# A change to a kernel

A Trainium2 kernel in raw Bass. Each change is traced through the code before it is run; then its result is given, and at the end why.

## The inputs

From the reference program:

~~~python
D_MODEL = 1024
BATCH = 1
SEQ = 512
DEPTH = 2
N_EVEN = (DEPTH + 1) // 2
N_ODD = DEPTH // 2
HEAD_DIM = 64
D_CONV_A = D_MODEL // 2
N_FOX_HEADS = (D_MODEL // 2) // HEAD_DIM
D_FOX = N_FOX_HEADS * HEAD_DIM
SHORT_CONV_WIDTH = 3
CONFORMER_CONV_WIDTH = 31
BLOCK_Q = 128
_FF_RAW = -(-8 * D_MODEL // 3)
D_FF = -(-_FF_RAW // 256) * 256
RMS_EPS = 1e-6
LN_EPS = 1e-5
OFF_GB = 0
OFF_GC = OFF_GB + D_CONV_A
OFF_XA = OFF_GC + D_CONV_A
OFF_Q = OFF_XA + D_CONV_A
OFF_K = OFF_Q + D_FOX
OFF_V = OFF_K + D_FOX
OFF_F = OFF_V + D_FOX
D_IN_EVEN = OFF_F + N_FOX_HEADS
N_A_LAYERS = DEPTH // 2
N_B_LAYERS = DEPTH - N_A_LAYERS
HG_EXPAND = 128
HG_HEADS = D_MODEL // HG_EXPAND
HG_DV = D_MODEL // HG_HEADS
HG_CHUNK = 32
ATT_HEAD_DIM = 64
ATT_Q_HEADS = D_MODEL // ATT_HEAD_DIM
ATT_KV_HEADS = 2
ATT_GROUP = ATT_Q_HEADS // ATT_KV_HEADS
WINDOW = 128
D_FF_2 = 2816
CONV_WIDTH = 3
EPS = 1e-6
F32 = jnp.float32
_drawn_inputs = setup_inputs
def setup_inputs(seed=0):
    out = dict(first_inputs(seed))
    for name, value in second_inputs(seed + 1).items():
        if name != "x":
            out[name + "_2"] = value
    return out
def setup_inputs(seed=0):
    import zlib
    import numpy as np
    out = dict(_drawn_inputs(seed))
    spreads = {}
    factors = {'b_pw1': 4.04,
     'ln_b': 4.315,
     'hg_norm_2': 6.962,
     'hg_lb_logits_2': 8.0,
     'hg_out_norm_2': 8.0,
     'kv_norm_2': 8.0,
     'attn_norm_2': 8.0,
     'attn_sinks_2': 8.0,
     'ffn_norm_2': 5.213,
     'ffn_conv_b_2': 8.0,
     'final_norm_2': 2.837}
    for name, (base, spread) in spreads.items():
        noise = np.random.default_rng([zlib.crc32(name.encode()), seed]).standard_normal(out[name].shape)
        drawn = base * np.exp(spread * noise) if base else spread * noise
        out[name] = __import__('jax').numpy.asarray(drawn.astype(out[name].dtype))
    for name, factor in factors.items():
        out[name] = (out[name] * factor).astype(out[name].dtype)
    return out
~~~

## The kernel

This version passes the check below. Parts that the changes do not touch are left out, as marked.

~~~python
from contextlib import ExitStack
import concourse.bass as bass
from concourse import mybir
F32 = mybir.dt.float32
F32R = mybir.dt.float32r
U32 = mybir.dt.uint32
ALU = mybir.AluOpType
ACT = mybir.ActivationFunctionType
AX_X = mybir.AxisListType.X
P = 128
T = 512
D = 1024
KC = D // P
TT = T // P
FF = 2816
FC = FF // P
FOX_HEADS, FOX_DIM = 8, 64
HG_HEADS = 8
SWA_HEADS, SWA_DIM, WINDOW = 16, 64, 128
SHORT_TAPS, LONG_TAPS, FFN_TAPS = 3, 31, 3
RMS_EPS, LN_EPS = 1e-6, 1e-5
LOW_ROW = 32
NEVER = -1e30
LEVELS = (1, 2, 4, 8, 16, 32, 64)
RING = 4
AHEAD = 3
# ... lines 27 to 32 stand in the diff
    ("a_q", 4), ("a_k", 4), ("a_v", 4), ("a_conv", 12), ("a_out", 8), ("a_ffn_in", 2 * FC), ("a_ffn_out", FC),
    ("b_in", 16), ("b_out", 8), ("b_ffn_in", 2 * FC), ("b_ffn_out", FC),
    ("c_fq", 16), ("c_i", 8), ("c_g", 8), ("c_out", 8), ("c_ffn_in", 2 * FC), ("c_ffn_out", FC),
    ("d_kv", 2), ("d_q", 8), ("d_out", 8), ("d_ffn_in", 2 * FC), ("d_ffn_out", FC),
)
def starts(parts):
    at, out = 0, {}
    for name, n in parts:
        out[name] = at
        at += n
    return out, at
SLOT, N_SLOTS = starts(SLOT_PARTS)
VEC_PARTS = (
# ... lines 46 to 48 left out
    ("hg_norm", KC), ("lb_logits", 2 * KC), ("hg_out_norm", 1), ("kv_norm", KC), ("attn_norm", KC),
# ... lines 50 to 53 left out
STATS = ("a_pre", "a_post", "a_fpre", "a_fpost", "b_pre", "b_post", "b_fpre", "b_fpost",
         "c_pre", "c_fpre", "d_pre", "d_fpre", "final")
DIRECT = ("b_var", "c_head")
ORDER = STATS[:5] + ("b_var",) + STATS[5:9] + ("c_head",) + STATS[9:]
SQ, _ = starts([(s, KC) for s in ORDER])
LATE = ("a_post", "a_fpost", "b_post", "b_fpost", "final")
ACC, _ = starts([(s, KC - 2 if s in LATE else KC - 1) for s in STATS])
POST, _ = starts([(s, DVE_NORMS) for s in LATE[:4]])
SUM, _ = starts([(s, 1) for s in STATS])
USED, _ = starts([(s, KC) for s in DIRECT])
RS, _ = starts([(s, HG_HEADS if s == "c_head" else 1) for s in ORDER])
# ... lines 65 to 71 stand in the diff
FULL, _ = starts([(s, 6) for s in "abcd"])
HID, _ = starts([(s, FC) for s in "abcd"])
CONVG, _ = starts([(s, 2 * FC) for s in "cd"])
def tap_order(chunks, per_slot):
    items, done, at, made = [], {}, 0, 0
# ... lines 77 to 94 left out
    while tap(KC):
        pass
    for c in PE_CHUNKS:
        last = ("slot", 2 * c + 3) if c < KC - 1 else ("gated", c)
        items.insert(items.index(last) + 4, ("low", c))
    return items, done
def build(nc, weights, vectors, squares, select_d, masks_d, x_t, out_t):
    with ExitStack() as ctx:
        def sb(name, shape, dt, where=ctx):
            return where.enter_context(nc.sbuf_tensor(name, shape, dt))
        def sem(name):
            return ctx.enter_context(nc.semaphore(name))
# ... lines 107 to 109 left out
        u_hi = sb("u_hi", [P, KC, T], F32R)
        u_lo = sb("u_lo", [P, KC, T], F32R)
        with ExitStack() as landing:
            raw = sb("raw", [P, RING, D], F32, landing)
        w_lo = sb("w_lo", [P, RING, D], F32R)
        w_hi = sb("w_hi", [P, RING, D], F32R)
        sq = sb("sq", [P, 2, T], F32)
        ut = sb("ut", [P, 2, T], F32)
        acc = sb("acc", [P, T], F32)
        rs = sb("rs", [P, T], F32)
        vec = sb("vec", [P, N_VEC], F32)
        identity = sb("identity", [P, P], F32)
        ident = identity[:, :]
# ... lines 123 to 125 left out
        rs_tok = sb("rs_tok", [P, TT], F32)
        eps = sb("eps", [P, 2], F32)
# ... lines 128 to 162 left out
        with ExitStack() as hgrn:
# ... lines 164 to 168 left out
            cf = sb("cf", [P, HG_HEADS, T], F32, hgrn)
            cv = sb("cv", [P, TT, D], F32, hgrn)
            cg = sb("cg", [P, KC, T], F32, hgrn)
            ca = sb("ca", [P, 4, T], F32, hgrn)
# ... lines 173 to 176 left out
        with ExitStack() as swa:
            dq = sb("dq", [P, KC, T], F32, swa)
            dk = sb("dk", [P, 2, T], F32, swa)
            dv = sb("dv", [P, TT, P], F32, swa)
# ... lines 181 to 189 left out
        bank = [ctx.enter_context(nc.psum_tensor(f"bank{i}", [P, T], F32)) for i in range(8)]
        STAT, TOK_STAT = bank[4], bank[5]
        raw_landed = [sem(f"raw_landed{j}") for j in range(RING)]
        hi_ready, w_ready, slot_done = sem("hi_ready"), sem("w_ready"), sem("slot_done")
        x_landed = [sem(f"x_landed{c}") for c in range(KC)]
        gain_landed, vec_landed, consts_landed, mask_landed, dist_landed = (sem(n) for n in (
            "gain_landed", "vec_landed", "consts_landed", "mask_landed", "dist_landed"))
        acc_ready, sum_full, scaled_ready, t2_ready = sem("acc_ready"), sem("sum_full"), sem("scaled_ready"), sem("t2_ready")
        wf_ready, wt_ready, zh_ready, zl_ready, dg_ready, dg_used, tap_full, tap_evac = (sem(n) for n in (
            "wf_ready", "wt_ready", "zh_ready", "zl_ready", "dg_ready", "dg_used", "tap_full", "tap_evac"))
        consts_made = sem("consts_made")
        sq_ready, sq_used, rs_ln, rs_ready = sem("sq_ready"), sem("sq_used"), sem("rs_ln"), sem("rs_ready")
        ut_ready, uh_ready, u_ready = sem("ut_ready"), sem("uh_ready"), sem("u_ready")
        made_ready, normed_0, normed, h_ready = (sem(n) for n in ("made_ready", "normed_0", "normed", "h_ready"))
        out_full = sem("out_full")
        gate_ready, ht_ready, hh_ready, hid_ready = sem("gate_ready"), sem("ht_ready"), sem("hh_ready"), sem("hid_ready")
        gconv0_ready, gconv_ready = sem("gconv0_ready"), sem("gconv_ready")
        scaled_out, y_ready, yp_ready, y_stored = (sem(n) for n in ("scaled_out", "y_ready", "yp_ready", "y_stored"))
        a_evac, f_full, f_read, f_exp, f_ln, logf, c_ready = (sem(n) for n in (
            "a_evac", "f_full", "f_read", "f_exp", "f_ln", "logf", "c_ready"))
        gc_evac, gc_ready, z_ready, sconv = sem("gc_evac"), sem("gc_ready"), sem("z_ready"), sem("sconv")
        qk_evac, qkh_ready, qkl_ready, f_evac, c_high, c_low, zeroed, rounded = (sem(n) for n in ("qk_evac", "qkh_ready", "qkl_ready", "f_evac", "c_high", "c_low", "zeroed", "rounded"))
        tok_full, tok_ln, tok_ready = sem("tok_full"), sem("tok_ln"), sem("tok_ready")
        scores_ready, max_ready, exp_ready, inv_ready, p_ready = (sem(n) for n in (
            "scores_ready", "max_ready", "exp_ready", "inv_ready", "p_ready"))
        pt_full, pt_ready, o_ready, oh_ready, ol_ready = (sem(n) for n in (
            "pt_full", "pt_ready", "o_ready", "oh_ready", "ol_ready"))
        b_evac, b_sig, bz_ready, taps, pool_taps, pool_prod, pool_bias, mean_full, mean_ready, xc_ready, yn_ready = (sem(n) for n in (
            "b_evac", "b_sig", "bz_ready", "taps", "pool_taps", "pool_prod", "pool_bias", "mean_full", "mean_ready", "xc_ready", "yn_ready"))
        lb_step, c_evac, c_sig, c_qkf, i_evac, g_evac, g_ready = (sem(n) for n in (
# ... lines 220 to 226 stand in the diff
            "dpt_full", "dpt_ready", "do_ready", "doh_ready", "dol_ready"))
        def col(name, i=0, n=1):
            return vec[:, VEC[name] + i:VEC[name] + i + n]
        def window_bank(n, e):
# ... lines 231 to 234 left out
        def pre_gain(split, c):
            name, at = {"a_pre": ("mix_pre", 0), "b_pre": ("mix_pre", KC), "c_pre": ("hg_norm", 0), "d_kv": ("kv_norm", 0),
                        "d_q": ("attn_norm", 0), "a_fpre": ("ffn_pre", 0), "b_fpre": ("ffn_pre", KC),
                        "c_fpre": ("ffn_norm_2", 0), "d_fpre": ("ffn_norm_2", KC)}[split]
            return col(name, at + c)
# ... lines 240 to 247 left out
        def ffn_full(eng, l, n):
# ... lines 249 to 251 left out
            else:
                eng.wait_ge(slot_done, SLOT[f"{l}_ffn_out"] + HALF * (half + 1))
# ... lines 254 to 256 left out
        def _(sp):
            def load(s, j, n):
                sp.dma_start(raw[:, j, :], weights[n]).then_inc(raw_landed[j], 16)
# ... lines 260 to 273 left out
            with sp.Fori(1, N_SLOTS // RING) as i:
                for j in range(RING):
                    sp.wait_ge(slot_done, RING * (i - 1) + j + 1)
                    sp.dma_start(raw[:, j, :], weights[bass.ds(RING * i + j, 1)].rearrange("o p n -> p (o n)"))\
                      .then_inc(raw_landed[j], 16)
            for n in range(N_SLOTS - N_SLOTS % RING, N_SLOTS):
                sp.wait_ge(slot_done, n - RING + 1)
# ... lines 281 to 289 left out
        def _(pool):
            def low_part(s, j):
                pool.wait_ge(hi_ready, s + 1)
                pool.tensor_tensor(w_lo[:, j, :], raw[:, j, :], w_hi[:, j, :].bitcast(F32), ALU.subtract)\
                    .then_inc(w_ready, 1)
            def low_parts(a, b):
                if b - a >= RING:
                    with pool.Fori(0, (b - a) // RING) as i:
                        for n in range(RING):
                            low_part(RING * i + a + n, (a + n) % RING)
                for s in range(b - (b - a) % RING, b):
                    low_part(s, s % RING)
            def norm_output(stat):
                pool.wait_ge(rs_ready, RS[stat] + 1)
                pool.wait_ge(made_ready, MADE[f"{stat[0]}_{'ffn' if 'f' in stat else 'mix'}"] + KC)
                for c in range(DVE_NORMS, KC):
                    pool.tensor_tensor(m[:, c, :], m[:, c, :], rs[:, :], ALU.mult).then_inc(normed, 1)
            def conv_tap(c, tap):
                w = col("w_dw", tap * KC + c).to_broadcast([P, T])
# ... lines 309 to 311 left out
                    pool.tensor_tensor(by[:, c, :], bz[:, c, 0:T], w, ALU.mult).then_inc(pool_taps, 1)
                    return
                after(pool, pool_taps, n if tap > 1 else 0)
                pool.tensor_tensor(bprod[:, :], bz[:, c, tap:tap + T], w, ALU.mult).then_inc(pool_prod, 1)
# ... lines 316 to 322 stand in the diff
            low_parts(SLOT["b_in"] + AHEAD - 1, SLOT["b_in"] + AHEAD)
            for item in POOL_ITEMS:
                if item[0] == "slot":
                    s = SLOT["b_in"] + AHEAD + item[1]
                    low_part(s, s % RING)
                elif item[0] == "tap":
                    conv_tap(item[1], item[2])
            for c in POOL_CHUNKS:
                pool.wait_ge(pool_taps, POOL_DONE[c, LONG_TAPS - 1])
                pool.tensor_tensor(by[:, c, :], by[:, c, :], col("b_dw", c).to_broadcast([P, T]), ALU.add).then_inc(pool_bias, 1)
            low_parts(SLOT["b_out"] + AHEAD, SLOT["b_ffn_in"] + AHEAD - 1)
            norm_output("b_post")
            low_parts(SLOT["b_ffn_in"] + AHEAD - 1, SLOT["c_fq"] + AHEAD - 1)
            norm_output("b_fpost")
            low_parts(SLOT["c_fq"] + AHEAD - 1, N_SLOTS)
            pool.wait_ge(rs_ready, RS["final"] + 1)
            for c in POOL_LAST:
                pool.wait_ge(scaled_out, c + 1)
                pool.tensor_tensor(m[:, c, :], m[:, c, :], rs[:, :], ALU.mult).then_inc(yp_ready, 1)
        @block.tensor
        def _(pe):
            def product(out, wh, wl, xh, xl, start, stop):
                pe.matmul(out, wh, xh, start=start, stop=False)
                pe.matmul(out, wh, xl, start=False, stop=False)
                return pe.matmul(out, wl, xh, start=False, stop=stop)
            def weight(part, j, k, n=P):
                return part[:, j, k * n:(k + 1) * n]
            def chunk(s, i, out, xh, xl, ready=None, ks=range(KC)):
                j = s % RING
                pe.wait_ge(w_ready, s + RING * i + 1)
                for k in ks:
                    if ready:
                        ready(k)
                    last = product(out, weight(w_hi, j, k), weight(w_lo, j, k), xh[:, k, :], xl[:, k, :],
                                   k == 0, k == KC - 1)
                if ks[-1] == KC - 1:
                    last.then_inc(slot_done, 1)
            def two_chunks(s, outs, xh, xl, ready, ready_hi=None):
                pe.wait_ge(w_ready, s + 2)
                for k in range(KC):
                    if k == 0 and ready_hi:
                        ready_hi()
                        for w in (w_hi, w_lo):
                            for e in range(2):
                                pe.matmul(outs[e][:, :], weight(w, (s + e) % RING, 0), xh[:, 0, :], start=w is w_hi, stop=False)
                        ready(0)
                        for e in range(2):
                            pe.matmul(outs[e][:, :], weight(w_hi, (s + e) % RING, 0), xl[:, 0, :], start=False, stop=False)
                        continue
                    ready(k)
                    for e in range(2):
                        j = (s + e) % RING
                        last = product(outs[e][:, :], weight(w_hi, j, k), weight(w_lo, j, k), xh[:, k, :], xl[:, k, :],
                                       k == 0, k == KC - 1)
                        if k == KC - 1:
                            last.then_inc(slot_done, 1)
            def token_major(s, banks, first, final, free=None):
                j = s % RING
                pe.wait_ge(w_ready, s + 1)
                for t in range(TT):
                    if free:
                        free(t)
                    for k in range(2):
                        xs = slice(t * P, (t + 1) * P)
                        kk = 2 * first + k
                        last = product(banks[t][:, :], u_hi[:, kk, xs], u_lo[:, kk, xs],
# ... lines 389 to 391 left out
            def mean_square(name):
# ... lines 393 to 400 left out
                if name in TOK:
                    for t in range(TT):
                        last = pe.matmul(TOK_STAT[:, t:t + 1], acc[:, t * P:(t + 1) * P], ones[:, 0:1], start=True, stop=True)
                    last.then_inc(tok_full, 1)
            def normed_input(name):
                return lambda k: pe.wait_ge(u_ready, SPLIT[name] + k + 1)
# ... lines 407 to 434 left out
            def feed_forward(l):
# ... lines 436 to 450 left out
                def back(half, n, i=0, first=False, final=False):
# ... lines 452 to 456 left out
                    for c in range(4):
                        for kk in range(2):
# ... lines 459 to 462 left out
                            last = product(bank[4 * (1 - half) + c][:, :], *ws, *xs, first and kk == 0, final and kk == 1)
# ... lines 464 to 485 left out
            for k in range(KC):
                wide = [w[:, k, :, :].rearrange("p r n -> p (r n)") for w in (wf_hi, wf_lo)]
                last = product(bank[4][:, :], *wide, u_hi[:, k, :], u_lo[:, k, :], k == 0, k == KC - 1)
# ... lines 489 to 504 left out
            def attend(hd, between):
                r = slice(64 * (hd % 2), 64 * (hd % 2) + 64)
                pe.wait_ge(p_ready, 4 * hd + 4)
                for kt in range(TT):
                    for qb in range(kt, TT):
                        last = pe.transpose(bank[4 + kt][:, qb * P:(qb + 1) * P], ap[:, qb, kt * P:(kt + 1) * P], ident)
# ... lines 511 to 514 left out
                for kt in range(TT):
                    pe.wait_ge(pt_ready, 4 * hd + kt + 1)
                    last = pe.matmul(bank[3][r, kt * P:T], av[:, kt, hd * FOX_DIM:(hd + 1) * FOX_DIM],
# ... lines 518 to 565 left out
            for n, c in enumerate(CONV_ORDER):
# ... lines 567 to 572 left out
                last = pe.matmul(STAT[:, :], ones[:, :], by[:, c, :], start=(n == 0), stop=(n == KC - 1))
# ... lines 574 to 615 left out
            for g in range(2):
                for lv in range(N_LEVEL):
# ... lines 618 to 620 left out
                    for e in range(4):
# ... lines 622 to 629 left out
                        for t in range(TT):
# ... lines 631 to 636 left out
                            last = pe.matmul(out, ck[:, hd, s], queries, start=True, stop=True)
                        last.then_inc(level_full, 1)
# ... lines 639 to 644 left out
                for e in range(4):
# ... lines 646 to 651 left out
                    for t in range(TT):
                        last = pe.matmul(bank[e][:, t * P:(t + 1) * P], cv[:, t, hd * P:(hd + 1) * P],
                                         ca[:, e, t * P:(t + 1) * P], start=(t == 0), stop=False, skip_group_check=True)
                    last.then_inc(pv_part, 1)
                for far in range(2):
                    for e in range(4):
# ... lines 658 to 661 left out
                        if far == 0:
                            for i in range(2):
                                last = pe.matmul(bank[4 + e][:, i * P:(i + 1) * P], ck[:, hd, 2 * i * P:(2 * i + 1) * P],
                                                 cq[:, hd, (2 * i + 1) * P:(2 * i + 2) * P], start=True, stop=True)
                        else:
                            for i in range(2):
                                last = pe.matmul(bank[4 + e][:, 2 * i * P:2 * (i + 1) * P], ck[:, hd, i * P:(i + 1) * P],
                                                 cq[:, hd, 2 * P:4 * P], start=True, stop=True)
                        last.then_inc(far_full, 1)
                    for e in range(4):
                        hd = 4 * g + e
                        pe.wait_ge(far_kept, 8 * g + 4 * far + e + 1)
                        for i in range(2):
                            if far == 0:
                                last = pe.matmul(bank[e][:, (2 * i + 1) * P:(2 * i + 2) * P],
                                                 cv[:, 2 * i, hd * P:(hd + 1) * P], ca[:, e, i * P:(i + 1) * P],
                                                 start=False, stop=False, skip_group_check=True)
                            else:
                                last = pe.matmul(bank[e][:, 2 * P:4 * P], cv[:, i, hd * P:(hd + 1) * P],
                                                 ca[:, e, 2 * i * P:2 * (i + 1) * P], start=False, stop=(i == 1),
                                                 skip_group_check=True)
# ... lines 683 to 704 stand in the diff
                for n in range(TT):
                    lo = 0 if n else P
                    if c == 1:
                        pe.wait_ge(ds_ready, 8)
                    if c >= 2:
                        pe.wait_ge(dpt_ready, 4 * (c - 1))
                    for e in range(2):
                        r = slice(64 * e, 64 * e + 64)
                        last = pe.matmul(window_bank(n, e)[:, lo:],
                                         dq[r, c, n * P:(n + 1) * P], dk[r, kv, (n - 1) * P + lo:(n + 1) * P],
                                         start=True, stop=True)
                    last.then_inc(ds_full, 1)
            def window_transpose(c):
                pe.wait_ge(ds_ready, 8 * min(c + 2, KC))
                for n in range(TT):
                    pe.wait_ge(ds_p, 8 * c + 2 * n + 2)
                    for kt in range(0 if n else 1, 2):
                        for e in range(2):
                            last = pe.transpose(bank[4 + n][:, (2 * kt + e) * P:(2 * kt + e + 1) * P],
                                                ds_[:, c % 2, n, e, kt * P:(kt + 1) * P], ident)
                    last.then_inc(dpt_full, 1)
            def window_values(c):
# ... lines 727 to 730 left out
                for n in range(TT):
                    pe.wait_ge(dpt_ready, 4 * c + n + 1)
                    for e in range(2):
                        first = 0 if n else 1
                        for kt in range(first, 2):
                            last = pe.matmul(o[64 * e:64 * e + 64, n * P:(n + 1) * P],
                                             dv[:, n - 1 + kt, 64 * kv:64 * kv + 64],
                                             dpt[:, n, (2 * kt + e) * P:(2 * kt + e + 1) * P],
# ... lines 739 to 753 stand in the diff
                if c + 1 < KC:
                    pe.wait_ge(d_q_evac, c + 2)
                    window_scores(c + 1)
                if c + 2 < KC:
# ... lines 758 to 761 left out
            def window_ready(k):
                if k in (2, 5):
                    window_transpose(KC - 2 if k == 2 else KC - 1)
                elif k in (3, 6):
# ... lines 766 to 771 left out
        def _(act):
            def log_table(n):
                act.activation(spare[:, n:n + 1], ones[:, 0:1], ACT.Ln)
            def high_part(s, i=0):
                j = s % RING
                act.wait_ge(raw_landed[j], 16 * i + 16 * (s // RING + 1))
                act.activation(w_hi[:, j, :], raw[:, j, :], ACT.Copy).then_inc(hi_ready, 1)
            def slot_over(s, i=0):
                act.wait_ge(slot_done, s + RING * i + 1)
                if s + AHEAD < N_SLOTS:
                    high_part(s + AHEAD, i)
            def square(name, c, src, bias=0.0):
                if c >= 2:
                    if name in DIRECT:
                        act.wait_ge(sq_used, USED[name] + c - 1)
                    else:
                        act.wait_ge(acc_ready, ACC[name] + max(c - 2, 1))
                act.activation(sq[:, c % 2, :], src, ACT.Square, bias=bias).then_inc(sq_ready, 1)
            def root(name, i=0, src=STAT, scale=1.0 / D, e=0, to=rs):
                n = RS[name] + i
# ... lines 792 to 802 stand in the diff
                for c in chunks:
                    act.wait_ge(x_landed[c] if resid is None else h_ready, 16 if resid is None else RESID[resid] + c + 1)
                    square(name, c, h[:, c, :])
            def scaled_input(split, resid, chunks=range(KC)):
                for c in chunks:
                    act.wait_ge(x_landed[c] if resid is None else h_ready, 16 if resid is None else RESID[resid] + c + 1)
                    act.activation(u_hi[:, c, :], h[:, c, :], ACT.Identity, scale=pre_gain(split, c)).then_inc(uh_ready, 1)
            def first_slots(s, stat):
                for n in range(3):
                    slot_over(s + n)
                root(stat)
            def high_of(name, c, dst):
                act.wait_ge(ut_ready, VALUE[name] + c + 1)
                act.activation(dst, ut[:, (VALUE[name] + c) % 2, :], ACT.Copy).then_inc(uh_ready, 1)
            def square_out(part, stat, bias=None):
                for n in range(KC):
                    act.wait_ge(slot_done, SLOT[part] + n + 1)
                    square(stat, n, bank[n % 4][:, :], bias(n) if bias else 0.0)
                    if n < KC - 1:
                        high_part(SLOT[part] + n + AHEAD)
                root(stat)
                high_part(SLOT[part] + KC - 1 + AHEAD)
            def feed_forward(l, second):
                s0, s1 = SLOT[f"{l}_ffn_in"], SLOT[f"{l}_ffn_out"]
                def pair(i, b, over=True):
# ... lines 828 to 831 left out
                    if second is not None:
# ... lines 833 to 835 left out
                        act.activation(gconv[:, b, :], ut[:, b, :], ACT.Identity, bias=one("ffn_conv_b", second * FC),
                                       scale=one("ffn_conv_w", (second * FFN_TAPS + 2) * FC)).then_inc(gconv0_ready, 1)
# ... lines 838 to 993 left out
            for n in range(16):
# ... lines 995 to 998 left out
                if n % 2:
                    act.activation(cq[:, c, :], ut[:, c % 2, :], ACT.Sigmoid).then_inc(c_sig, 1)
                else:
                    act.activation(cf[:, c, :], cf[:, c, :], ACT.Sigmoid).then_inc(c_sig, 1)
            slot_over(SLOT["c_fq"] + 15)
            def value_over(n):
                if n % 4 < 3:
                    slot_over(SLOT["c_i"] + n)
                else:
                    half = slice(512 * (n // 4), 512 * (n // 4) + 512)
                    act.wait_ge(slot_done, SLOT["c_i"] + n + 1)
                    for t in range(TT):
                        act.activation(cv[:, t, half], bank[t][:, :], ACT.Copy, scale=rs_tok[:, t:t + 1]).then_inc(i_evac, 1)
                    slot_over(SLOT["c_i"] + n)
            def gate_over(n):
                slot_over(SLOT["c_g"] + n)
                act.wait_ge(g_evac, n + 1)
                act.activation(cg[:, n, :], cg[:, n, :], ACT.Silu).then_inc(g_ready, 1)
            def head_norm(hd):
                src = bank[2 + hd % 2] if hd < 4 else bank[hd]
                act.wait_ge(sq_used, USED["c_head"] + hd + 1)
                if hd:
                    act.wait_ge(ut_ready, VALUE["c_out"] + hd)
                root("c_head", hd, src, 1.0 / P, to=rs_head)
                high_of("c_out", hd, ccat_hi[:, hd, :])
            for g in range(2):
                for lv in range(8):
                    if g and 1 <= lv <= 4:
                        square("c_head", lv - 1, cf[:, lv - 1, :])
                    (gate_over if g else value_over)(lv)
                    if g and 1 <= lv <= 4:
                        head_norm(lv - 1)
                if g:
                    log_table(8)
                for far in range(2):
                    for e in range(4):
                        w = T if far else 2 * P
# ... lines 1036 to 1050 stand in the diff
            for hd in last_heads:
                high_of("c_out", hd, ccat_hi[:, hd, :])
            def add_over(l):
                for n in range(KC):
                    slot_over(SLOT[f"{l}_out"] + n)
# ... lines 1056 to 1059 left out
            for half in range(2):
                way_back("c", half)
                scaled_input("d_kv", "c_ffn", range(4 * half, 4 * half + 4))
                square_h("d_pre", "c_ffn", range(4 * half, 4 * half + 4))
                last_back("c", half)
            act.dma_start(dist[:, :], squares[:, 2 * P:]).then_inc(dist_landed, 16)
            slot_over(SLOT["d_kv"])
# ... lines 1067 to 1081 stand in the diff
                act.activation(es, es, ACT.Exp).then_inc(ds_sink, 1)
                for n in range(TT):
                    lo = 0 if n else P
                    for e in range(2):
                        i, p = 2 * n + e, ds_[:, c % 2, n, e, lo:]
                        act.activation(p, p, ACT.Exp, bias=nm[:, i:i + 1], accum_out=den[:, i:i + 1]).then_inc(ds_exp, 1)
# ... lines 1088 to 1090 left out
            for c in range(KC):
                for n in range(TT):
# ... lines 1093 to 1095 left out
                    act.activation(dpt[:, n, lo:], bank[4 + n][:, lo:], ACT.Copy).then_inc(dpt_ready, 1)
# ... lines 1097 to 1101 left out
                act.activation(dcat_hi[:, c, :], bank[2 + c % 2][:, :], ACT.Copy).then_inc(doh_ready, 1)
            add_over("d")
            feed_forward("d", 1)
            for half in range(2):
# ... lines 1106 to 1109 left out
                for c in range(4 * half, 4 * half + 4):
                    act.activation(m[:, c, :], h[:, c, :], ACT.Identity, scale=col("final_norm", c)).then_inc(scaled_out, 1)
                last_back("d", half)
        @block.vector
        def _(dve):
            def split_value(name, c, make):
                if c >= 2:
                    dve.wait_ge(u_ready, SPLIT[name] + c - 1)
                make(ut[:, (VALUE[name] + c) % 2, :]).then_inc(ut_ready, 1)
            def low_of(name, c, dst, hi):
                dve.wait_ge(uh_ready, SPLIT[name] + c + 1)
                dve.wait_ge(ut_ready, VALUE[name] + c + 1)
                dve.tensor_tensor(dst, ut[:, (VALUE[name] + c) % 2, :], hi.bitcast(F32), ALU.subtract).then_inc(u_ready, 1)
            def sum_squares(name, chunks=range(1, KC)):
                for c in chunks:
                    dve.wait_ge(sq_ready, SQ[name] + c + 1)
                    if c >= 2:
                        dve.wait_ge(acc_ready, ACC[name] + c - 1)
                    dve.tensor_tensor(acc[:, :], sq[:, 0, :] if c == 1 else acc[:, :], sq[:, c % 2, :], ALU.add).then_inc(acc_ready, 1)
            def scaled_low(split, c):
                dve.wait_ge(uh_ready, SPLIT[split] + c + 1)
                dve.scalar_tensor_tensor(out=u_lo[:, c, :], in0=h[:, c, :], scalar=pre_gain(split, c), in1=u_hi[:, c, :].bitcast(F32),
                                         op0=ALU.mult, op1=ALU.subtract).then_inc(u_ready, 1)
            stat_of = {"a_mix": "a_post", "a_ffn": "a_fpost", "b_mix": "b_post", "b_ffn": "b_fpost"}
            def norm_add(made, gain, at, split, stat):
                def norm(c):
                    dve.tensor_tensor(m[:, c, :], m[:, c, :], rs[:, :], ALU.mult).then_inc(normed_0, 1)
# ... lines 1137 to 1151 left out
                sum_squares(stat)
            def keep_chunk(stat, n, src, bias=None):
                dve.wait_ge(sq_ready, SQ[stat] + n + 1)
                if bias is not None:
                    dve.tensor_scalar(m[:, n, :], src[:, :], bias, None, ALU.add).then_inc(made_ready, 1)
                else:
                    dve.tensor_copy(m[:, n, :], src[:, :]).then_inc(made_ready, 1)
                if 1 <= n < KC - 1:
                    sum_squares(stat, (n,))
            def keep_out(part, stat, bias=None):
                for n in range(KC):
                    dve.wait_ge(slot_done, SLOT[part] + n + 1)
                    keep_chunk(stat, n, bank[n % 4], bias(n) if bias else None)
            def add_out(l):
                for n in range(KC + 1):
                    if n < KC:
                        dve.wait_ge(slot_done, SLOT[f"{l}_out"] + n + 1)
# ... lines 1169 to 1171 left out
                    if n >= 2:
                        sum_squares(f"{l}_fpre", (n - 1,))
            def add_ffn(l, stat, split=None):
                for half in range(2):
                    for n in range(4 * half, 4 * half + 4):
                        src = ffn_full(dve, l, n)
# ... lines 1178 to 1186 stand in the diff
                    return t[:, j, :] if isinstance(i, int) else t[:, bass.ds(j, 1), :].rearrange("p o t -> p (o t)")
                def pair(i, b):
                    j = 2 * i + b
                    scaled = gconv if second is None else ut
                    dve.wait_ge(slot_done, s0 + 2 * j + 1)
# ... lines 1192 to 1195 left out
                    dve.tensor_tensor(scaled[:, b, :], bank[2 * b][:, :], rs[:, :], ALU.mult).then_inc(scaled_ready, 1)
                    if second is not None:
                        dve.wait_ge(gconv0_ready, HID[l] - HID["c"] + j + 1)
                        for tap in (1, 0):
# ... lines 1200 to 1204 left out
                            dve.scalar_tensor_tensor(out=gconv[:, b, back:], in0=ut[:, b, 0:T - back], scalar=w,
                                                     in1=gconv[:, b, back:], op0=ALU.mult, op1=ALU.add).then_inc(gconv_ready, 1)
                    dve.wait_ge(slot_done, s0 + 2 * j + 2)
                    dve.wait_ge(gate_ready, HID[l] + j + 1)
                    dve.tensor_tensor(ut[:, b, :], gconv[:, b, :], bank[2 * b + 1][:, :], ALU.mult).then_inc(ht_ready, 1)
                    dve.wait_ge(ht_ready, HID[l] + j + 1)
                    dve.tensor_tensor(ut[:, b, :], ut[:, b, :], rs[:, :], ALU.mult).then_inc(t2_ready, 1)
                    dve.wait_ge(t2_ready, HID[l] + j + 1)
                    hi, lo = at(hid_hi, j, i), at(hid_lo, j, i)
                    dve.tensor_scalar(hi, ut[:, b, :], 1.0, None, ALU.mult).then_inc(hh_ready, 1)
                    dve.wait_ge(hh_ready, HID[l] + j + 1)
                    dve.tensor_tensor(lo, ut[:, b, :], hi.bitcast(F32), ALU.subtract).then_inc(hid_ready, 1)
# ... lines 1217 to 1221 left out
            def keep_ffn(l, stat):
                for n in range(KC):
                    keep_chunk(stat, n, ffn_full(dve, l, n))
            dve.memset(ones[:, :], 1.0).then_inc(consts_made, 1)
            dve.memset(eps[:, 0:1], RMS_EPS)
# ... lines 1227 to 1232 stand in the diff
            dve.tensor_tensor(wf_lo[:, :, :, :], wf, wf_hi[:, :, :, :].bitcast(F32), ALU.subtract).then_inc(wf_ready, 1)
            dve.wait_ge(rs_ready, RS["a_pre"] + 1)
            def low_qk(n):
                dve.wait_ge(qkh_ready, n + 1)
                hi, lo = (aq_hi, aq_lo) if n < 4 else (ak_hi, ak_lo)
                dve.tensor_tensor(lo[:, n % 4, :], ut[:, n % 2, :], hi[:, n % 4, :].bitcast(F32), ALU.subtract).then_inc(qkl_ready, 1)
            for n in range(8):
                dve.wait_ge(slot_done, n + 1)
                if n >= 2:
                    dve.wait_ge(qkl_ready, n - 1)
                dve.scalar_tensor_tensor(out=ut[:, n % 2, :], in0=bank[n % 4][:, :], scalar=FOX_DIM ** -0.5 if n < 4 else 1.0,
                                         in1=rs[:, :], op0=ALU.mult, op1=ALU.mult).then_inc(qk_evac, 1)
# ... lines 1245 to 1247 left out
            f8 = slice(0, FOX_HEADS)
            dve.wait_ge(f_full, 1)
            dve.tensor_tensor(ap[f8, 0, :], bank[4][f8, :], rs[f8, :], ALU.mult).then_inc(f_evac, 1)
# ... lines 1251 to 1255 left out
            dve.scalar_tensor_tensor(out=ap[f8, 2, :], in0=ap[f8, 0, :], scalar=0.0, in1=ap[f8, 1, :],
                                     op0=ALU.min, op1=ALU.subtract).then_inc(logf, 1)
# ... lines 1258 to 1262 left out
            dve.tensor_tensor(ac2[LOW_ROW:LOW_ROW + FOX_HEADS, :], ac[:, :], ac2[f8, :].bitcast(F32), ALU.subtract).then_inc(c_low, 1)
            nmax, rsum, rinv = small[:, 0:8], small[:, 8:16], small[:, 48:56]
            for hd in range(FOX_HEADS):
# ... lines 1266 to 1277 left out
                for n in range(hd * 12 // 8, (hd + 1) * 12 // 8):
                    c, kind = n // 3, n % 3
                    dve.wait_ge(slot_done, SLOT["a_conv"] + n + 1)
# ... lines 1281 to 1378 left out
            for n in range(17):
# ... lines 1380 to 1390 left out
                if n % 2:
# ... lines 1392 to 1394 left out
                    dve.tensor_scalar(ck[:, c, :], cf[:, c, :], -1.0, 1.0, ALU.mult, ALU.add).then_inc(c_qkf, 1)
# ... lines 1396 to 1400 left out
            def keep_level(g, lv, e):
                dve.wait_ge(level_full, 4 * (8 * g + lv) + e + 1)
                if g and lv == 0:
                    dve.wait_ge(co_full, e + 1)
# ... lines 1405 to 1409 left out
                else:
# ... lines 1411 to 1413 left out
                    kept = ca[:, e, :].rearrange("p (t b two s) -> p t b two s", t=TT, two=2, s=mm)[:, :, :, 1, :]
# ... lines 1415 to 1418 left out
            def products(level, hd, e):
                if level == 0:
                    return cf[:, hd, :]
                return (ct1 if level % 2 else ct2)[:, e, 0:T >> level]
            def decay(g, lv, e):
                hd = 4 * g + e
                if lv == 1:
                    dve.tensor_tensor(cq[:, hd, :], cq[:, hd, :], cf[:, hd, :], ALU.mult).then_inc(upd, 1)
# ... lines 1427 to 1435 left out
                dve.tensor_tensor(q, q, even, ALU.mult).then_inc(upd, 1)
                dve.tensor_tensor(k, k, odd, ALU.mult).then_inc(upd, 1)
                dve.tensor_tensor(products(lv - 1, hd, e), prod[:, :, 0], prod[:, :, 1], ALU.mult).then_inc(upd, 1)
            def gate_evac(n):
# ... lines 1440 to 1449 stand in the diff
                    dst, cg[:, hd, :], rs_head[:, :] if hd < 4 else ca[:, hd - 4, :], ALU.mult))
            def head_low(hd):
                low_of("c_out", hd, ccat_lo[:, hd, :], ccat_hi[:, hd, :])
            for g in range(2):
                for lv in range(1, 9):
                    for e in range(4):
                        keep_level(g, lv - 1, e)
                        decay(g, lv, e)
                    if g:
                        if 3 <= lv <= 6:
                            head_low(lv - 3)
# ... lines 1461 to 1471 stand in the diff
            add_out("c")
            feed_forward("c", 0)
            add_ffn("c", "d_pre", "d_kv")
# ... lines 1475 to 1481 stand in the diff
                                         in1=rs[:, :], op0=ALU.mult, op1=ALU.mult).then_inc(d_q_evac, 1)
            query_evac(0)
            query_evac(1)
            dve.wait_ge(dist_landed, 16)
            def pairs_of(x):
                return x.rearrange("p (n e) -> p n e", e=2)
            def window_max(c):
                top, nm, _, es = window_small(c)
                sink2 = col("sinks", 2 * c, 2).unsqueeze(1).to_broadcast([P, TT, 2])
# ... lines 1491 to 1507 left out
                dve.tensor_tensor(pairs_of(es), sink2, pairs_of(top), ALU.subtract).then_inc(ds_nm, 1)
            def window_probs(c):
                _, _, den, es = window_small(c)
# ... lines 1511 to 1544 left out
    before = 0 if lv <= 1 else 4 + 12 * (lv - 2)
# ... lines 1546 to 1593 left out
    for hd in range(FOX_HEADS):
# ... lines 1595 to 1611 left out
~~~

## The check

Each version is built for the chip and then run in the instruction-level simulator with its race detector on. The run must end, and the outputs must be finite and agree with the reference within bounds. A version can fail by a data race, a semaphore race, a deadlock, NaN or inf, wrong values, a read of memory that it has not written, or a refusal by the build. The simulator fills memory that was never written with NaN and refuses most reads of bytes that still belong to an earlier tile. The race detector takes semaphore waits and drains, with what follows from them, as order. Queue order serves between TensorE's matmuls and transposes, except in the row-tile case below; on another engine it does not order a compute instruction's write after an earlier compute instruction's read, whatever the distance. It also counts as data races, when nothing orders them, two engines on one PSUM bank and 32-partition quadrant, reads included; two matmuls from different row tiles of one tiling mode into one bank and quadrant; and two Pool instructions in which different Q7 cores both read or both write the same 16 partitions, the cores being counted from each operand's start partition. A wait on an engine's compute instruction covers its earlier compute instructions. Most reads of SBUF or PSUM bytes last written under another tensor's name are refused, padding included.

## Change 1, to the kernel above

~~~diff
--- before.py
+++ after.py
@@ -27,6 +27,7 @@
 HALF = FC // 2
 DVE_CHUNKS, POOL_CHUNKS, PE_CHUNKS = (0, 2, 3, 4, 5), (1,), (6, 7)
 DVE_LAST, POOL_LAST = (0, 1, 3, 4, 6), (2, 5, 7)
+DVE_SLOTS = 2
 DVE_NORMS = 2
 CONV_ORDER = (0, 2, 3, 4, 6, 1, 7, 5)
 SLOT_PARTS = (
@@ -65,7 +66,7 @@
 SPLITS = ("a_pre", "a_gate", "a_fpre", "b_pre", "b_ln", "b_fpre", "c_pre", "c_out", "c_fpre", "d_kv", "d_q", "d_fpre")
 SPLIT, _ = starts([(s, 4 if s == "a_gate" else KC) for s in SPLITS])
 VALUE, _ = starts([("a_gate", 4), ("b_ln", KC), ("c_out", KC)])
-TOK, _ = starts([(s, 1) for s in ("a_pre", "c_pre", "d_pre")])
+TOK, _ = starts([(s, 1) for s in ("a_pre", "c_pre")])
 RESID, _ = starts([(s, KC) for s in ("a_mix", "a_ffn", "b_mix", "b_ffn", "c_mix", "c_ffn", "d_mix", "d_ffn")])
 NORMED, _ = starts([(s, KC - DVE_NORMS) for s in ("a_mix", "a_ffn", "b_mix", "b_ffn")])
 MADE, _ = starts([(s, KC) for s in ("a_mix", "a_ffn", "b_mix", "b_ffn")])
@@ -220,7 +221,7 @@
             "lb_step", "c_evac", "c_sig", "c_qkf", "i_evac", "g_evac", "g_ready"))
         level_full, level_kept, upd, pv_part, far_full, far_kept, co_full, co_evac, cg_mul = (sem(n) for n in (
             "level_full", "level_kept", "upd", "pv_part", "far_full", "far_kept", "co_full", "co_evac", "cg_mul"))
-        d_k_evac, d_kv_ready, d_q_evac = sem("d_k_evac"), sem("d_kv_ready"), sem("d_q_evac")
+        d_kv_evac, d_vt_full, d_kv_ready, d_q_evac = (sem(n) for n in ("d_kv_evac", "d_vt_full", "d_kv_ready", "d_q_evac"))
         ds_full, ds_ready, ds_max, ds_m, ds_nm, ds_exp, ds_sink, ds_den, ds_p = (sem(n) for n in (
             "ds_full", "ds_ready", "ds_max", "ds_m", "ds_nm", "ds_exp", "ds_sink", "ds_den", "ds_p"))
         dpt_full, dpt_ready, do_ready, doh_ready, dol_ready = (sem(n) for n in (
@@ -316,7 +317,8 @@
                 pool.wait_ge(pool_prod, n - POOL_CHUNKS.index(c))
                 pool.wait_ge(pool_taps, n)
                 pool.tensor_tensor(by[:, c, :], by[:, c, :], bprod[:, :], ALU.add).then_inc(pool_taps, 1)
-            low_parts(0, SLOT["a_ffn_in"] + AHEAD - 1)
+            pool.wait_ge(w_ready, DVE_SLOTS)
+            low_parts(DVE_SLOTS, SLOT["a_ffn_in"] + AHEAD - 1)
             norm_output("a_post")
             low_parts(SLOT["a_ffn_in"] + AHEAD - 1, SLOT["b_in"] + AHEAD - 1)
             norm_output("a_fpost")
@@ -683,22 +685,14 @@
                         last.then_inc(pv_part if far == 0 else co_full, 1)
             def heads_ready(k):
                 if k == 0:
-                    pe.wait_ge(co_evac, 6)
+                    pe.wait_ge(cg_mul, 6)
                 if 1 <= k <= 4:
                     head_square(3 + k)
                 pe.wait_ge(u_ready, SPLIT["c_out"] + k + 1)
             out_chunks("c_out", ccat_hi, ccat_lo, added("c_mix"), heads_ready)
             feed_forward("c")
             pe.wait_ge(h_ready, RESID["c_ffn"] + 6)
-            chunk(SLOT["d_kv"], 0, bank[0][:, :], u_hi, u_lo, normed_input("d_kv"))
-            jv = (SLOT["d_kv"] + 1) % RING
-            pe.wait_ge(w_ready, SLOT["d_kv"] + 2)
-            for t in range(TT):
-                for k in range(KC):
-                    ts = slice(t * P, (t + 1) * P)
-                    last = product(bank[1][:, ts], u_hi[:, k, ts], u_lo[:, k, ts], weight(w_hi, jv, k), weight(w_lo, jv, k),
-                                   k == 0, k == KC - 1)
-            last.then_inc(slot_done, 1)
+            two_chunks(SLOT["d_kv"], bank[0:2], u_hi, u_lo, normed_input("d_kv"))
             mean_square("d_pre")
             def window_scores(c):
                 kv = c // 4
@@ -739,15 +733,15 @@
                                              start=(kt == first), stop=(kt == 1))
                 last.then_inc(do_ready, 1)
             def query_slot(n, ks):
-                if ks[0]:
-                    pass
-                elif n < 4:
-                    pe.wait_ge(d_kv_ready, 4 + TT)
-                else:
+                if n >= 4 and not ks[0]:
                     pe.wait_ge(d_q_evac, n - 1)
                 chunk(SLOT["d_q"] + n, 0, bank[n % 2][:, :], u_hi, u_lo, ks=ks)
             two_chunks(SLOT["d_q"], bank[2:4], u_hi, u_lo, normed_input("d_q"), high_input("d_q"))
-            pe.wait_ge(d_kv_ready, 4 + TT)
+            pe.wait_ge(d_kv_evac, 2)
+            for t in range(TT):
+                last = pe.transpose(bank[0][:, t * P:(t + 1) * P], ut[:, 1, t * P:(t + 1) * P], ident)
+            last.then_inc(d_vt_full, 1)
+            pe.wait_ge(d_kv_ready, 5)
             pe.wait_ge(d_q_evac, 1)
             window_scores(0)
             for c in range(KC):
@@ -792,11 +786,12 @@
                 if name in SUM:
                     act.wait_ge(sum_full, SUM[name] + 1)
                 act.activation(to[:, :], src[:, :], ACT.Ln, bias=eps[:, e:e + 1], scale=scale).then_inc(rs_ln, 1)
+                if name in TOK:
+                    act.wait_ge(tok_full, TOK[name] + 1)
+                    act.activation(rs_tok[:, :], TOK_STAT[:, 0:TT], ACT.Ln, bias=eps[:, e:e + 1], scale=scale).then_inc(tok_ln, 1)
                 act.wait_ge(rs_ln, n + 1)
                 act.activation(to[:, :], to[:, :], ACT.Exp, scale=-0.5).then_inc(rs_ready, 1)
                 if name in TOK:
-                    act.wait_ge(tok_full, TOK[name] + 1)
-                    act.activation(rs_tok[:, :], TOK_STAT[:, 0:TT], ACT.Ln, bias=eps[:, e:e + 1], scale=scale).then_inc(tok_ln, 1)
                     act.wait_ge(tok_ln, TOK[name] + 1)
                     act.activation(rs_tok[:, :], rs_tok[:, :], ACT.Exp, scale=-0.5).then_inc(tok_ready, 1)
             def square_h(name, resid, chunks=range(KC)):
@@ -1036,15 +1031,17 @@
                         act.wait_ge(far_full, 8 * g + 4 * far + e + 1)
                         act.wait_ge(pv_part, 8 * g + 4 * far + e + 1)
                         act.activation(ca[:, e, 0:w], bank[4 + e][:, 0:w], ACT.Copy).then_inc(far_kept, 1)
-                for e in range(4):
-                    act.wait_ge(co_full, 4 * g + e + 1)
-                    act.activation(cf[:, 4 * g + e, :], bank[e][:, :], ACT.Copy).then_inc(co_evac, 1)
+                for e in range(4 if g == 0 else 0):
+                    act.wait_ge(co_full, e + 1)
+                    act.activation(cf[:, e, :], bank[e][:, :], ACT.Copy).then_inc(co_evac, 1)
             last_heads = range(4, HG_HEADS)
-            for hd in last_heads:
-                act.wait_ge(co_evac, hd + 1)
-                square("c_head", hd, cf[:, hd, :])
-                act.wait_ge(sq_used, USED["c_head"] + hd + 1)
-                act.activation(ca[:, hd - 4, :], bank[hd][:, :], ACT.Ln, bias=eps[:, 0:1], scale=1.0 / P).then_inc(rs_ln, 1)
+            for hd in range(4, HG_HEADS + 2):
+                if hd < HG_HEADS:
+                    act.wait_ge(co_full, hd + 1)
+                    square("c_head", hd, bank[hd - 4][:, :])
+                if hd >= 6:
+                    act.wait_ge(sq_used, USED["c_head"] + hd - 1)
+                    act.activation(ca[:, hd - 6, :], bank[hd - 2][:, :], ACT.Ln, bias=eps[:, 0:1], scale=1.0 / P).then_inc(rs_ln, 1)
             for hd in last_heads:
                 act.wait_ge(rs_ln, RS["c_head"] + hd + 1)
                 act.activation(ca[:, hd - 4, :], ca[:, hd - 4, :], ACT.Exp, scale=-0.5).then_inc(rs_ready, 1)
@@ -1067,15 +1064,13 @@
             slot_over(SLOT["d_kv"] + 1)
             scaled_input("d_q", "c_ffn")
             root("d_pre")
-            act.wait_ge(d_k_evac, 1)
+            act.wait_ge(d_kv_evac, 1)
             for kv in range(2):
                 for half in range(2):
                     act.activation(dk[64 * half:64 * half + 64, kv, :], ut[64 * kv:64 * kv + 64, 0, :], ACT.Copy)\
                        .then_inc(d_kv_ready, 1)
-            act.wait_ge(tok_ready, TOK["d_pre"] + 1)
-            for t in range(TT):
-                act.activation(dv[:, t, :], bank[1][:, t * P:(t + 1) * P], ACT.Copy, scale=rs_tok[:, t:t + 1])\
-                   .then_inc(d_kv_ready, 1)
+            act.wait_ge(d_vt_full, 1)
+            act.activation(dv[:, :, :], bank[0][:, :].rearrange("p (t n) -> p t n", t=TT), ACT.Copy).then_inc(d_kv_ready, 1)
             def window_exp(c):
                 _, nm, den, es = window_small(c)
                 act.wait_ge(ds_nm, 2 * c + 2)
@@ -1178,9 +1173,11 @@
                         dve.tensor_tensor(h[:, n, :], h[:, n, :], src[:, :], ALU.add).then_inc(h_ready, 1)
                         if split and n % 4:
                             scaled_low(split, n - 1)
+                        elif not split and n >= 2:
+                            sum_squares(stat, (n - 1,))
                     if split:
                         scaled_low(split, 4 * half + 3)
-                    sum_squares(stat, range(max(4 * half, 1), 4 * half + (3 if half and stat in LATE else 4)))
+                        sum_squares(stat, range(max(4 * half, 1), 4 * half + 4))
             def feed_forward(l, second):
                 s0 = SLOT[f"{l}_ffn_in"]
                 def at(t, j, i):
@@ -1227,6 +1224,9 @@
             dve.memset(eps[:, 1:2], LN_EPS).then_inc(consts_made, 1)
             dve.memset(az[:, 0:SHORT_TAPS - 1], 0.0)
             for c in range(KC):
+                if c < DVE_SLOTS:
+                    dve.wait_ge(hi_ready, c + 1)
+                    dve.tensor_tensor(w_lo[:, c, :], raw[:, c, :], w_hi[:, c, :].bitcast(F32), ALU.subtract).then_inc(w_ready, 1)
                 scaled_low("a_pre", c)
             sum_squares("a_pre")
             dve.wait_ge(wf_ready, 1)
@@ -1440,10 +1440,17 @@
                 dve.wait_ge(slot_done, SLOT["c_g"] + n + 1)
                 dve.tensor_tensor(cg[:, n, :], bank[n % 2][:, :], rs[:, :], ALU.mult).then_inc(g_evac, 1)
             def head_value(hd):
-                dve.wait_ge(co_evac, hd + 1)
+                if hd < 4:
+                    dve.wait_ge(co_evac, hd + 1)
+                    src = cf[:, hd, :]
+                else:
+                    dve.wait_ge(co_full, hd + 1)
+                    dve.wait_ge(sq_ready, SQ["c_head"] + hd + 1)
+                    src = bank[hd - 4][:, :]
                 dve.wait_ge(g_ready, hd + 1)
-                dve.scalar_tensor_tensor(out=cg[:, hd, :], in0=cf[:, hd, :], scalar=col("hg_out_norm"), in1=cg[:, hd, :],
+                dve.scalar_tensor_tensor(out=cg[:, hd, :], in0=src, scalar=col("hg_out_norm"), in1=cg[:, hd, :],
                                          op0=ALU.mult, op1=ALU.mult).then_inc(cg_mul, 1)
+            def head_norm(hd):
                 dve.wait_ge(cg_mul, hd + 1)
                 dve.wait_ge(rs_ready, RS["c_head"] + hd + 1)
                 split_value("c_out", hd, lambda dst: dve.tensor_tensor(
@@ -1461,11 +1468,14 @@
                         gate_evac(lv - 1)
                         if 2 <= lv <= 5:
                             head_value(lv - 2)
+                            head_norm(lv - 2)
                 for e in range(4):
                     dve.wait_ge(far_full, 8 * g + e + 1)
                     decay(g, 9, e)
             for hd in range(4, HG_HEADS):
                 head_value(hd)
+            for hd in range(4, HG_HEADS):
+                head_norm(hd)
                 if hd > 4:
                     head_low(hd - 1)
             head_low(HG_HEADS - 1)
@@ -1475,7 +1485,8 @@
             for c in range(KC):
                 scaled_low("d_q", c)
             dve.wait_ge(rs_ready, RS["d_pre"] + 1)
-            dve.tensor_tensor(ut[:, 0, :], bank[0][:, :], rs[:, :], ALU.mult).then_inc(d_k_evac, 1)
+            for i in range(2):
+                dve.tensor_tensor(ut[:, i, :], bank[i][:, :], rs[:, :], ALU.mult).then_inc(d_kv_evac, 1)
             def query_evac(n):
                 dve.wait_ge(slot_done, SLOT["d_q"] + n + 1)
                 dve.scalar_tensor_tensor(out=dq[:, n, :], in0=bank[2 + n if n < 2 else n % 2][:, :], scalar=SWA_DIM ** -0.5,
~~~

### Trace

1. Hunks in the diff's order:
- `DVE_SLOTS = 2`.
- `TOK` loses `d_pre`.
- Semaphores: `d_kv_evac` and `d_vt_full` are new, `d_k_evac` goes.
- Pool waits `w_ready` 2 and starts `low_parts` at slot 2.
- `heads_ready(0)` waits `cg_mul` 6. The `d_kv` product becomes `two_chunks` into banks 0 and 1.
- `query_slot` loses a wait. Four transposes of `ut[:, 1]` go into bank 0, and `d_kv_ready` is expected at 5.
- `root` moves the token Ln forward.
- Act copies to `cf` only for group 0. Heads 4 to 7 are squared from PSUM, with Ln staggered by two.
- Act fills `dv` with one copy from bank 0.
- `add_ffn` moves the squares sums.
- DVE makes low parts 0 and 1.
- `head_value` is split from `head_norm`, and the last loop runs in two passes.
- DVE evacuates banks 0 and 1 into `ut`.

2. Low parts. `a_ffn_in` starts at 4+4+4+12+8 = 32, so `low_parts(2, 34)` has 32 slots. `Fori(0, 8)` covers 2..5 first, 18..21 at i=4, 30..33 last, with ring index `(2+n)%4`; the remainder range(34, 34) is empty. Slots 0 and 1 come from DVE, giving `w_ready` 1 and 2. Can Pool's increment satisfy PE's wait for 1 or 2? Pool first executes `pool.wait_ge(w_ready, DVE_SLOTS)`, so no.

3. `raw` is taken in the closed `landing` stack, so `w_lo` may lie on it. DVE reads and writes the same slot elementwise in fp32, after `hi_ready` c+1 shows Act has read it. SP refills slot 0 only after `slot_done` 1, which follows PE's `w_ready` wait and so DVE's read. Slot 4's low part likewise follows `hi_ready` 5, after slot 0's product.

4. Does DVE now block the start? It needs `hi_ready` 1 and 2 before `scaled_low` 0 and 1, while Act's squares from c=2 need `acc_ready`, produced after all eight. That would hang only if Act's high part 1 came behind square 2. Act's opening lines are left out; no printed line shows such an order.

5. `root`: the token Ln waits `tok_full`. In `mean_square` the token matmuls are printed with no wait of their own between them and the increment. The Exps still wait `rs_ln` and `tok_ln`. `a_pre` and `c_pre` have indices 0 and 1, and no printed reader of `rs_tok` for `d_pre` remains.

6. Group 1 heads, counts. `cg_mul` is incremented only by `head_value`, in order 0..7, so 6 means heads 4 and 5 have left banks 0 and 1. DVE's read follows `sq_ready`, so Act's square is over as well; no pair of engines shares a bank. Banks 2 and 3 (heads 6, 7) must be read before PE reaches them. PE's k=4 needs `u_ready` for head 4, and `head_norm(4)` comes after all four `head_value` calls, so both banks are free from then on. `out_chunks` is partly hidden, yet the old wait `co_evac` 6 protected the same two banks.

7. Is there a cycle? Square 4 needs `sq_used` base+3 and square 5 base+4, both met by heads 0..3 (Act's `head_norm(3)` waited base+4). So `cg_mul` 6 is reachable and PE runs k=0. At k=1 it squares head 4 (used 5), so square 6 goes; at k=2 head 5 (used 6), so square 7 goes. Act's Ln at hd=6 waits base+5 and reads bank 4 into `ca` 0; at hd=7 base+6, bank 5; hd=8 base+7, bank 6; hd=9 base+8, bank 7. PE's k=3 needs head 3's low part, made at lv 6, and `head_square(6)` needs square 6. At k=4 `head_square(7)` precedes the wait for head 4. All eight squares and four Lns therefore finish before anything needs `head_norm(4)`. No cycle.

8. `ca` is overwritten by Ln after `sq_used` base+5, which PE gives after its last far product; TensorE matmuls finish in program order, as the Trainium skill's page "TensorE: Matmul & The Clock Gate" states. Writing `ca` is ordered. `rs_ln` still rises once per head, and Exp waits base+hd+1.

9. DVE's second pass: `head_norm(4)` waits `u_ready` base+3 and `head_norm(5)` base+4, both met by the lows made at lv 3..6. `head_low(4)` comes next, then `head_norm(6)` waits base+5. `ut` rotation holds. Inside the g loop both functions are called in sequence, as one was earlier. `co_evac` now stops at 4, and the printed wait is `hd + 1` for hd<4. Any wait for more in left-out lines is not visible.

10. `d_kv`: `two_chunks` waits `w_ready` s+2 and increments `slot_done` for e=0 then e=1. Banks 0 and 1 were freed by `h_ready` RESID+6. Slot s+1's high part comes from `slot_over(s-2)`, so no dependence on slot s. Act overwrites `u_hi` for `d_q` only after `slot_over` of both slots.

11. Value path: stationary weights give bank 1 as [v dim, token]; times `rs` in `ut[:, 1]`; a transpose of block t gives [token, v dim] in bank 0, columns t*128. That is what `dv[:, t, :]` held before. DVE takes one PSUM and one SBUF input, both legal. The last reads of `ut` by Act and DVE in `feed_forward("c")` precede, through `hid_ready` and the slots. DVE's `scaled_low("d_q")` waits `uh_ready`, which Act gives after both `slot_done`, so its bank reads are ordered.

12. Bank 0 conflicts: PE transposes after `d_kv_evac` 2, so DVE has finished bank 0 and bank 1. Act copies after `d_vt_full`. PE waits `d_kv_ready` 5 (four `dk` pieces plus one) before `window_scores(0)`, and the query slots on banks 0 and 1 follow in the loop; that covers the removed wait. Chain: PE's `d_q` product needs DVE's lows only; DVE's evacuation needs Act's `root`; Act's `dv` needs PE. It is acyclic.

13. `add_ffn` for `final`: at n=2 chunk 1 is summed, at n=4 chunk 3, at n=7 chunk 6: six increments, equal to ACC's KC-2. Square 2 and square 3 need one sum, given at n=2. Square 4 needs two (n=3), square 7 five (n=6). DVE at n=5 needs square 4, whose `h_ready` 5 was already given. With split, the sums are 1..3 and 4..7, seven in all.

14. No printed line produces a fault. The riskiest new access is DVE's and Act's read of banks 0 to 3 beside PE's `c_out` products, closed by `pe.wait_ge(cg_mul, 6)` with `sq_ready` in front of `head_value`. What remains open is the hidden start of Act and hidden `co_evac` uses, where a hang would be the shape of failure. The forecast is a pass.

Verdict before the run: it passes the check (chance of passing: 83 in 100).

### Result

The version passed the check.

## Why change 1 passed

A near version deadlocked:

~~~text
DeadlockException: Deadlock detected!
simulate(): machine quiescent with 7 timeline(s) still parked — deadlock:
  Core 0: ACT waits for PE, PE waits for DVE, DVE waits for ACT.
  The program has branches, so an instruction said to be still to come may never run.
  Core 0: ACT is stuck at I-9969 (Activation, kernel.py:1042): sq_used (Sem134) is 12 and must be >= 13. PE I-5711 (Matmult, kernel.py:615) would add 1, but comes 8 instructions after I-5702, where PE is stuck; 3 more instructions would add to it.
[cut]
~~~

From that version to this one:

~~~diff
--- before.py
+++ after.py
@@ -1036,9 +1036,11 @@
                     act.activation(cf[:, e, :], bank[e][:, :], ACT.Copy).then_inc(co_evac, 1)
             last_heads = range(4, HG_HEADS)
-            for hd in last_heads:
-                act.wait_ge(co_full, hd + 1)
-                square("c_head", hd, bank[hd - 4][:, :])
-                act.wait_ge(sq_used, USED["c_head"] + hd + 1)
-                act.activation(ca[:, hd - 4, :], bank[hd][:, :], ACT.Ln, bias=eps[:, 0:1], scale=1.0 / P).then_inc(rs_ln, 1)
+            for hd in range(4, HG_HEADS + 2):
+                if hd < HG_HEADS:
+                    act.wait_ge(co_full, hd + 1)
+                    square("c_head", hd, bank[hd - 4][:, :])
+                if hd >= 6:
+                    act.wait_ge(sq_used, USED["c_head"] + hd - 1)
+                    act.activation(ca[:, hd - 6, :], bank[hd - 2][:, :], ACT.Ln, bias=eps[:, 0:1], scale=1.0 / P).then_inc(rs_ln, 1)
             for hd in last_heads:
                 act.wait_ge(rs_ln, RS["c_head"] + hd + 1)
~~~

The weakest place is the hand-off of heads 4 to 7. Their values now stay in banks 0 to 3, and PE may start `c_out` only after `pe.wait_ge(cg_mul, 6)`. The sixth increment is `head_value(5)`, which waits `dve.wait_ge(sq_ready, SQ["c_head"] + hd + 1)`, so ACT must square head 5 first. PE makes the sum for head 4 only at k=1, by `head_square(3 + k)`, behind that wait.

The passing loop gives squares 4 and 5 before its first `sq_used` wait above 12, because the Ln part stands under `if hd >= 6:`; the waits inside `square` for heads 4 and 5 ask for 11 and 12, which heads 0 to 3 had already given. `cg_mul` therefore reaches 6, PE goes on, and each later Ln and square finds its count.

The near version put `act.wait_ge(sq_used, USED["c_head"] + hd + 1)` directly after square 4. `USED["c_head"]` is 8, so the wait is for 13, while heads 0 to 3 had brought the count to 12, as the message says. I-5711 is likely the matmul of head 4; the "3 more instructions" fit heads 5 to 7. ACT waited for PE, PE for DVE's sixth `cg_mul`, DVE for ACT's square 5. The deciding rule comes from the code: each engine's queue is in order, and the waits formed a ring. The message confirms the ring. The simulator pass says nothing about a chip; neither version is shown on one (not run).

The trace in hindsight. The forecast was right. Step 7 decided it: it ran the counts base+3 to base+8 against PE's k=1 to k=4, and they recount correctly.

Step 12 is false in "PE's `d_q` product needs DVE's lows only": it also needs `w_ready` s+2 and ACT's high parts. ACT issues `scaled_input("d_q", "c_ffn")` before `root("d_pre")`, so the chain stays acyclic.

Step 14 is false in "banks 0 to 3 [...] closed by `pe.wait_ge(cg_mul, 6)`": six covers banks 0 and 1. Banks 2 and 3 need all eight `head_value` calls, covered by the `u_ready` wait at k=4, as step 6 says.

Steps 4, 6 and 9 rested partly on left-out lines. The pass settles, for the simulator, ACT's opening order and any hidden `co_evac` wait.

To carry over. When an evacuation copy is removed and a consumer engine's start is gated on later reads of the PSUM bank, list what must be issued before that gate opens. Check that no engine feeding the gate first waits for work the consumer does behind it, here the Ln of head 4 before the square of head 5.
